# A change to a kernel

A Trainium2 kernel in Tile for eight cores. Each change is traced through the code before it is run; then its result is given, and at the end why.

## The inputs

From the reference program:

~~~python
D_MODEL = 1024
BATCH = 1
SEQ = 2048
DEPTH = 1
M_HEADS = 4
M_QK_DIM = 128
M_V_DIM = 256
M_QK_WIDTH = M_HEADS * M_QK_DIM
M_WIDTH = M_HEADS * M_V_DIM
G_HEADS = 8
G_QK_DIM = 128
G_V_DIM = 128
G_WIDTH = G_HEADS * G_V_DIM
CONV_WIDTH = 4
MIX_WIDTH = M_WIDTH + G_WIDTH
CHUNK = 64
EPS = 1e-6
IN_SPLITS = (M_QK_WIDTH, M_QK_WIDTH, M_WIDTH, M_WIDTH, M_WIDTH, M_HEADS, M_HEADS,
             3 * G_WIDTH, G_WIDTH, G_HEADS, G_HEADS)
IN_COLS = sum(IN_SPLITS)
kernel_name = "hymba_style_mlstm_gdn_hybrid"
_drawn_inputs = setup_float32
def setup_float32(seed: int = 0) -> dict:
    key = jax.random.key(0)
    ks = jax.random.split(key, 13)
    f32 = jnp.float32
    x = jax.random.normal(ks[0], (BATCH, SEQ, D_MODEL), f32)
    attn_norm = 1.0 + 0.02 * jax.random.normal(ks[1], (DEPTH, D_MODEL), f32)
    w_in = jax.random.normal(ks[2], (DEPTH, D_MODEL, IN_COLS), f32) * (D_MODEL ** -0.5)
    m_i_bias = 0.1 * jax.random.normal(ks[3], (DEPTH, M_HEADS), f32)
    m_f_bias = (jnp.linspace(3.0, 6.0, M_HEADS, dtype=f32)[None, :]
                + 0.1 * jax.random.normal(ks[4], (DEPTH, M_HEADS), f32))
    m_out_norm = 1.0 + 0.02 * jax.random.normal(ks[5], (DEPTH, M_WIDTH), f32)
    g_conv = jax.random.normal(ks[6], (DEPTH, CONV_WIDTH, 3 * G_WIDTH), f32) * (CONV_WIDTH ** -0.5)
    g_a_log = jnp.log(jax.random.uniform(ks[7], (DEPTH, G_HEADS), f32, 1.0, 16.0))
    dt = jnp.exp(jax.random.uniform(ks[8], (DEPTH, G_HEADS), f32, np.log(1e-3), np.log(1e-1)))
    g_dt_bias = dt + jnp.log(-jnp.expm1(-dt))
    g_out_norm = 1.0 + 0.02 * jax.random.normal(ks[9], (DEPTH, G_V_DIM), f32)
    w_out = jax.random.normal(ks[10], (DEPTH, MIX_WIDTH, D_MODEL), f32) * (MIX_WIDTH ** -0.5)
    final_norm = 1.0 + 0.02 * jax.random.normal(ks[11], (D_MODEL,), f32)
    return {"x": x, "attn_norm": attn_norm, "w_in": w_in, "m_i_bias": m_i_bias,
            "m_f_bias": m_f_bias, "m_out_norm": m_out_norm, "g_conv": g_conv,
            "g_a_log": g_a_log, "g_dt_bias": g_dt_bias, "g_out_norm": g_out_norm,
            "w_out": w_out, "final_norm": final_norm}
def setup_float32(seed=0):
    import zlib
    import numpy as np
    out = dict(_drawn_inputs(seed))
    spreads = {}
    factors = {'attn_norm': 3.353,
     'm_i_bias': 200.0,
     'm_out_norm': 135.992,
     'g_out_norm': 79.476,
     'final_norm': 22.525}
    for name, (base, spread) in spreads.items():
        noise = np.random.default_rng([zlib.crc32(name.encode()), seed]).standard_normal(out[name].shape)
        drawn = base * np.exp(spread * noise) if base else spread * noise
        out[name] = __import__('jax').numpy.asarray(drawn.astype(out[name].dtype))
    for name, factor in factors.items():
        out[name] = (out[name] * factor).astype(out[name].dtype)
    return out
def setup_inputs():
    return {k: jnp.asarray(v).astype(jnp.bfloat16) for k, v in setup_float32(0).items()}
~~~

## The kernel

This version passes the check below. Parts that the changes do not touch are left out, as marked.

~~~python
import math
from contextlib import ExitStack
import concourse.bass as bass
from concourse import mybir
from concourse.libnrt import PhysicalAddress, logical_to_physical_core_id
from concourse.replica_groups import get_dma_mask_from_physical
F32 = mybir.dt.float32
BF = mybir.dt.bfloat16
I32 = mybir.dt.int32
I16 = mybir.dt.int16
AF = mybir.ActivationFunctionType
OP = mybir.AluOpType
EPS = 1e-6
ALL = [list(range(8))]
LNC = -0.5 * math.log(128.0)
NEG = -1.0e9
def input_shard_spec():
    return {}
def kernel(tc, ins, outs):
    nc = tc.nc
    out = outs[0]
    ctx = ExitStack()
    V, A, G, T, SP = nc.vector, nc.scalar, nc.gpsimd, nc.tensor, nc.sync
    pid = nc.partition_id()
    h = pid // 2
    half = pid % 2
    with ExitStack() as ctx:
        cp = ctx.enter_context(tc.tile_pool(name="const", bufs=1))
        pp = ctx.enter_context(tc.tile_pool(name="psum", bufs=2, space=bass.MemoryType.PSUM))
        def C(shape, dt, name):
            return cp.tile(shape, dt, name=name)
        wp = ctx.enter_context(tc.tile_pool(name="work", bufs=2, reuse_waits="tile"))
        gctx = ExitStack()
        gp = gctx.enter_context(tc.tile_pool(name="grp", bufs=2, reuse_waits="tile"))
        wo = [C([128, 8, 1024], BF, f"wo{i}") for i in range(2)]
        def PS(shape, tag, dt=F32):
            return pp.tile(shape, dt, name=tag, tag=tag, bufs=dict(pp=3, sv=1, ek=2, rec=2)[tag])
        x = ins["x"][0]
        xv = x.rearrange("(j2 q r s) d -> q r j2 s d", j2=2, q=2, r=8)
        xs = [C([128, 1024], BF, f"xs{i}") for i in range(2)]
        for i in range(2):
            for j2 in range(2):
                (A if j2 else SP).dma_start(out=xs[i][j2 * 64 : j2 * 64 + 64, :],
                             in_=xv[i, bass.ds(pid, 1), j2].rearrange("o s d -> (o s) d"))
        gb = wo[1][:, 0, :]
        SP.dma_start(out=gb, in_=ins["attn_norm"][0].partition_broadcast(128))
        win = ins["w_in"][0].rearrange("(k p) c -> p k c", p=128)
        wgt = C([128, 9, 24], BF, "wgt")
        V.memset(wgt[:, 8, :], 0.0)
        SP.dma_start(out=wgt[:, 0:8, 0:8], in_=win[:, :, 4096:4104])
        SP.dma_start(out=wgt[:, 0:8, 8:24], in_=win[:, :, 8200:8216])
        wG = C([128, 8, 512], BF, "wG")
        def load_wg(i):
            base = (5128, 4104, 6152, 7176)[i]
            return SP.dma_start(out=wG[:, :, i * 128 : (i + 1) * 128],
                                in_=win[:, :, bass.ds(pid * 128 + base, 128)])
        for i in range(3):
            load_wg(i)
        gno = C([128, 1], BF, "gno")
        mno = C([128, 2], BF, "mno")
        SP.dma_start(out=gno[:], in_=ins["g_out_norm"].rearrange("o d -> d o"))
        SP.dma_start(out=mno[:], in_=ins["m_out_norm"][0, bass.ds(h * 256, 256)].rearrange("(c p) -> p c", p=128))
        cwT = C([128, 3, 4], BF, "cwT")
        cwv = ins["g_conv"][0].rearrange("t (b c) -> c b t", b=3)
        for i, b in enumerate((1, 0, 2)):
            SP.dma_start(out=cwT[:, i, :], in_=cwv[bass.ds(pid * 128, 128), b, :])
        SP.dma_start(out=wgt[:, 8, 0:4], in_=ins["m_i_bias"][0].partition_broadcast(128))
        SP.dma_start(out=wgt[:, 8, 4:8], in_=ins["m_f_bias"][0].partition_broadcast(128))
        SP.dma_start(out=wgt[:, 8, 16:24], in_=ins["g_dt_bias"][0].partition_broadcast(128))
        alog = C([128, 8], BF, "alog")
        SP.dma_start(out=alog[:], in_=ins["g_a_log"][0].partition_broadcast(128))
        wM = C([128, 8, 1024], BF, "wM")
        wov = ins["w_out"][0].rearrange("(k p) c -> p k c", p=128)
        def behind(trigger, loads):
            for ld in loads:
                tc.add_manual_dep(
                    ld.ins, trigger.ins.name,
                    mybir.DependencyInfo(mybir.DependencyClass.Sync, mybir.DependencyReason.DATA),
                    reason="weights needed later leave the DMA queues to the gather of x",
                )
        def late_loads():
            loads = [load_wg(3)]
            for i, base in ((1, 512), (0, 0)):
                loads.append(SP.dma_start(out=wM[:, :, i * 128 : (i + 1) * 128],
                                          in_=win[:, :, bass.ds(h * 128 + base, 128)]))
            for i, base in enumerate((1024, 2048, 3072)):
                loads.append(SP.dma_start(out=wM[:, :, 256 + i * 256 : 512 + i * 256],
                                          in_=win[:, :, bass.ds(h * 256 + base, 256)]))
            for i in range(4):
                loads.append(SP.dma_start(out=wo[i // 2][:, (i % 2) * 4 : (i % 2) * 4 + 4, :],
                                          in_=wov[:, i * 4 : (i + 1) * 4, :]))
            return loads
        nhalf = C([128, 4], F32, "nhalf")
        V.memset(nhalf[:], -0.5)
        identb = C([128, 128], BF, "identb")
        G.memset(identb[:], 0.0)
        G.affine_select(out=identb[:], in_=identb[:], compare_op=OP.not_equal, fill=1.0, base=0,
                        pattern=[[-1, 128]], channel_multiplier=1)
        srcT = [wo[1][:, 4 + i, :].rearrange("p (j k s) -> p j k s", j=2, k=8) for i in range(2)]
        xnT = C([128, 4, 8, 8, 64], BF, "xnT")
        for i in range(2):
            junk = wo[1][:, 1, :]
            ssx = C([128, 1], F32, f"ssx{i}")
            A.activation(junk, xs[i][:], AF.Square, scale=1.0 / 32.0, accum_out=ssx[:])
            rx = C([128, 1], F32, f"rx{i}")
            V.tensor_scalar(ssx[:], ssx[:], EPS, None, op0=OP.add)
            G.tensor_tensor(rx[:], ssx[:], nhalf[:, 0:1], op=OP.pow)
            xn = wo[1][:, 2 + i, :]
            V.scalar_tensor_tensor(xn, xs[i][:], rx[:], gb, op0=OP.mult, op1=OP.mult)
            tp = PS([128, 8, 128], "sv", BF)
            for k in range(8):
                T.transpose(tp[:, k, :], xn[:, k * 128 : (k + 1) * 128], identb[:])
            tv = tp[:].rearrange("p k (j s) -> p k j s", j=2)
            for jj in range(2):
                (V.tensor_copy if jj == 0 else A.copy)(srcT[i][:, jj], tv[:, :, jj, :])
        warm = PS([128, 512], "pp")
        for _ in range(7):
            T.matmul(warm[:], lhsT=identb[:], rhs=wo[1][:, 4, 0:512], start=True, stop=True)
        with tc.collective(replica_groups=ALL, shared_outs=[xnT[:]], sems=4, stream="x") as cc:
            for j in range(4):
                cc.remote_dma_broadcast_einops(
                    xnT[:, j], srcT[j % 2][:, j // 2],
                    remote_sem=cc.sems[j], repeat="R p k s -> S p k R s",
                )
            behind(cc.triggers[3], late_loads())
            for j in range(4):
                cc.wait_inc(cc.sems[j], 16, acquire=[xnT[:, j]])
        identf = C([128, 128], F32, "identf")
        trif = C([128, 128], F32, "trif")
        onesf = C([128, 128], F32, "onesf")
        onec = C([128, 1], BF, "onec")
        mask2 = C([128, 256], BF, "mask2")
        V.tensor_copy(identf[:], identb[:])
        V.memset(onesf[:], 1.0)
        V.memset(onec[:], 1.0)
        G.affine_select(out=trif[:], in_=onesf[:], compare_op=OP.is_ge, fill=0.0, base=0,
                        pattern=[[1, 128]], channel_multiplier=-1)
        G.memset(mask2[:], 0.0)
        G.affine_select(out=mask2[:, 0:128], in_=mask2[:, 0:128], compare_op=OP.is_gt, fill=NEG, base=0,
                        pattern=[[-1, 128]], channel_multiplier=1)
        G.affine_select(out=mask2[:, 128:256], in_=mask2[:, 128:256], compare_op=OP.is_ge, fill=NEG, base=0,
                        pattern=[[1, 128]], channel_multiplier=-1)
        selm = C([128, 16], BF, "selm")
        V.memset(selm[:], 0.0)
        for b in (0, 32, 64):
            G.affine_select(out=selm[:], in_=selm[:], compare_op=OP.not_equal, fill=1.0, base=-b,
                            pattern=[[-1, 16]], channel_multiplier=1)
        SEL = C([128, 16, 128], BF, "SEL")
        G.tensor_copy(SEL[:], selm[:].unsqueeze(2).to_broadcast([128, 16, 128]))
        pi = C([128, 32], I32, "pi")
        ji = C([128, 32], I32, "ji")
        G.iota(pi[:], pattern=[[0, 32]], base=0, channel_multiplier=1)
        G.iota(ji[:], pattern=[[1, 32]], base=0, channel_multiplier=0)
        V.tensor_scalar(pi[:], pi[:], 31, None, op0=OP.bitwise_and)
        pf = C([128, 32], F32, "pf")
        jf = C([128, 32], F32, "jf")
        V.tensor_copy(pf[:], pi[:])
        V.tensor_copy(jf[:], ji[:])
        low = C([128, 32], F32, "low")
        up = C([128, 32], F32, "up")
# ... lines 161 to 163 left out
        V.tensor_tensor(Ic[:], pf[:], jf[:], op=OP.is_equal)
        V.tensor_tensor(pi[:], pi[:], ji[:], op=OP.bitwise_xor)
        V.tensor_copy(pf[:], pi[:])
        ge = C([128, 6, 32], BF, "ge")
        for l in range(6):
            V.tensor_scalar(ge[:, l, :], pf[:], float(2**l), None, op0=OP.is_ge)
        V.tensor_tensor(ge[:, 0:5, :], ge[:, 0:5, :], ge[:, 1:6, :], op=OP.subtract)
        m0 = C([128, 32], BF, "m0")
        V.tensor_tensor(m0[:], ge[:, 0, :], low[:], op=OP.mult)
        mU = C([128, 5, 32], I16, "mU")
        for l in range(1, 5):
            V.tensor_tensor(mU[:, l, :], ge[:, l, :], up[:], op=OP.mult)
        par = C([128, 8], F32, "par")
        G.iota(ji[:, 0:8], pattern=[[0, 4], [1, 2]], base=0, channel_multiplier=0)
        V.tensor_copy(par[:], ji[:, 0:8])
        hf = C([128, 1], F32, "hf")
        V.tensor_copy(hf[:], par[:, bass.ds(pid, 1)])
        lnc = C([128, 1], F32, "lnc")
        V.memset(lnc[:], LNC)
        lneps = C([128, 1], F32, "lneps")
        V.memset(lneps[:], math.log(EPS))
        diag = C([128, 3, 4, 128], BF, "diag")
        cwf = C([128, 3, 4], F32, "cwf")
        V.tensor_copy(cwf[:], cwT[:])
        for b in range(3):
            for t in range(4):
                V.tensor_scalar(diag[:, b, t, :], identb[:], cwf[:, b, t : t + 1], None, op0=OP.mult)
        gsc = C([128, 1], F32, "gsc")
        V.tensor_scalar(gsc[:], gno[:], 0.5, None, op0=OP.mult)
        msc = C([128, 2], F32, "msc")
        V.tensor_scalar(msc[:], mno[:], 0.25, None, op0=OP.mult)
        xnF = xnT[:].rearrange("p j k r s -> p j k (r s)")
        hpe = T.partition_id() % 2
        def xm(jj, k, lo, n):
            return xnF[:, bass.ds(hpe * 2 + jj, 1), k, lo : lo + n].rearrange("p o f -> p (o f)")
        wg4 = C([128, 9, 4], BF, "wg4")
        V.tensor_copy(wg4[:, :, 0:1], wgt[:, :, bass.ds(h, 1)])
        V.tensor_copy(wg4[:, :, 1:2], wgt[:, :, bass.ds(pid + 8, 1)])
        V.tensor_scalar(wg4[:, :, 2:3], wgt[:, :, bass.ds(h + 4, 1)], -1.0, None, op0=OP.mult)
        V.tensor_copy(wg4[:, :, 3:4], wgt[:, :, bass.ds(pid + 16, 1)])
        coef = C([128, 2], F32, "coef")
        V.memset(coef[:, 0:1], -1.0)
        al1 = C([128, 1], F32, "al1")
        V.tensor_copy(al1[:], alog[:, bass.ds(pid, 1)])
        A.activation(al1[:], al1[:], AF.Exp)
        V.tensor_scalar(coef[:, 1:2], al1[:], -1.0, None, op0=OP.mult)
        gps = PS([128, 16, 4], "rec")
        def gate_mm(g):
            for m in range(4):
                for k in range(8):
                    T.matmul(gps[:, g * 4 + m, :], lhsT=xnF[:, g, k, m * 128 : (m + 1) * 128],
                             rhs=wg4[:, k, :], start=(g == 0 and m == 0 and k == 0), stop=(g == 3 and m == 3 and k == 7),
                             skip_group_check=True)
        pre = C([128, 4, 16], F32, "pre")
        z2 = pre[:, 2:4, :]
        ab = C([128, 2, 16], F32, "ab")
        L2 = C([128, 2, 16], F32, "L2")
# ... lines 221 to 232 left out
        Q = C([128, 5, 16], F32, "Q")
# ... lines 234 to 239 left out
        G.affine_select(out=e127[:], in_=onesf[:], compare_op=OP.is_ge, fill=0.0, base=-127,
                        pattern=[[0, 128]], channel_multiplier=1)
        QH = C([128, 5, 8], F32, "QH")
# ... lines 243 to 253 left out
        RFB = C([128, 2, 128], BF, "RFB")
        RFm = C([128, 128], BF, "RFm")
        RFm2 = RFm[:].unsqueeze(1).to_broadcast([128, 2, 128])
        egq = C([128, 16], F32, "egq")
        def split3(src, i, n):
            V.tensor_copy(S3[:, i, 0:n], src)
            V.tensor_tensor(X32[:, 0:n], src, S3[:, i, 0:n], op=OP.subtract)
            V.tensor_copy(S3[:, i, 32 : 32 + n], X32[:, 0:n])
            V.tensor_tensor(S3[:, i, 64 : 64 + n], X32[:, 0:n], S3[:, i, 32 : 32 + n], op=OP.subtract)
            rps = PS([128, 128], "ek", BF)
            T.transpose(rps[:], S3[:, i, :], identb[:])
            return rps
        def gate_math():
            V.tensor_tensor(pre[:].rearrange("p a c -> p c a"), gps[:],
                            wg4[:, 8, :].unsqueeze(1).to_broadcast([128, 16, 4]), op=OP.add)
            V.scalar_tensor_tensor(ab[:], z2, -1.0, z2, op0=OP.mult, op1=OP.max)
            A.activation(ab[:], ab[:], AF.Exp, scale=-1.0)
            A.activation(ab[:], ab[:], AF.Ln, bias=1.0)
            V.scalar_tensor_tensor(ab[:], z2, 0.0, ab[:], op0=OP.max, op1=OP.add)
            V.tensor_tensor(L2[:], ab[:], coef[:].unsqueeze(2).to_broadcast([128, 2, 16]), op=OP.mult)
            A.activation(beta[:], pre[:, 1, :], AF.Tanh, scale=0.5)
            yield 0, 1800
            cps = PS([128, 2, 32], "ek")
            T.matmul(cps[:, 0, :], lhsT=trif[:], rhs=L2[:].rearrange("p a c -> p (a c)"), start=True, stop=True)
            T.matmul(cps[:, 1, :], lhsT=onesf[:], rhs=L2[:].rearrange("p a c -> p (a c)"), start=True, stop=True)
            V.tensor_copy(cs[:], cps[:])
            yield 400, 500
            rps = split3(gcol, 0, 16)
            A.copy(RFB[:, 1, :], rps[:])
            V.tensor_scalar(RFB[:, 0, :], rps[:], -1.0, None, op0=OP.mult)
            V.tensor_scalar(beta[:], beta[:], 1.0, 0.5, op0=OP.add, op1=OP.mult)
            V.tensor_scalar(nga[:], gcol, -1.0, LNC, op0=OP.mult, op1=OP.add)
            A.activation(eg2[:], cs[:, :, 16:32], AF.Exp)
            V.tensor_tensor(kex[:], gl, gcol, op=OP.subtract)
            A.activation(kex[:], kex[:], AF.Exp)
            A.activation(egq[:], gcol, AF.Exp, bias=lnc[:])
            yield 100, 0
        def stab_math():
            V.tensor_tensor_scan(inc[:], one16[:], cs[:, 1, 0:16], 0.0, op0=OP.mult, op1=OP.add)
            V.tensor_tensor(Q[:, 2, :], inc[:], cs[:, 1, 0:16], op=OP.subtract)
            V.tensor_tensor(Q[:, 2, :], Q[:, 2, :], cs[:, 0, 0:16], op=OP.add)
            V.tensor_tensor(Q[:, 0, :], pre[:, 0, :], Q[:, 2, :], op=OP.subtract)
            yield 0, 500
            ups = PS([16, 128], "ek")
            T.transpose(ups[:], Q[:, 0, :], identf[:])
            V.tensor_tensor_scan(lc[:], ones2[:], ups[:], -1.0e30, op0=OP.mult, op1=OP.max)
            yield 100, 500
            lps = PS([128, 16], "ek")
            T.transpose(lps[:], lc[:], identf[0:16, 0:16])
            V.tensor_copy(lcc[:], lps[:])
            yield 100, 400
            mps = PS([128, 16], "ek")
            T.matmul(mps[:], lhsT=e127[:], rhs=lcc[:], start=True, stop=True)
            V.tensor_tensor_scan(Q[:, 4, :], one16[:], mps[:], 0.0, op0=OP.mult, op1=OP.max)
            V.tensor_copy(Q[:, 3, 1:16], Q[:, 4, 0:15])
            V.tensor_tensor(Q[:, 1, :], lcc[:], Q[:, 3, :], op=OP.max)
            V.tensor_copy(QH[:], Q[:, :, bass.ds(half * 8, 8)])
            V.tensor_tensor(ws, uh, Meh, op=OP.subtract)
            V.tensor_tensor(dcy, Mph, Meh, op=OP.subtract)
            A.activation(wsd[:], wsd[:], AF.Exp)
            V.tensor_scalar(emt[:], Mh, -1.0, None, op0=OP.mult)
            yield 100, 1200
            rps = split3(emt[:], 1, 8)
            A.copy(RFm[:], rps[:])
            A.activation(fin[:], Mph, AF.Exp, scale=-1.0, bias=QH[:, 3, 0:1])
            V.tensor_tensor(emt[:], emt[:], Bh, op=OP.subtract)
            V.tensor_scalar(emt[:], emt[:], 41.0, None, op0=OP.min)
            A.activation(emt[:], emt[:], AF.Exp, scale=2.0, bias=lneps[:])
            V.tensor_scalar(ub[:], uh, LNC, None, op0=OP.add)
            V.tensor_scalar(mpb[:], Mph, LNC, None, op0=OP.add)
            yield 100, 0
# ... lines 325 to 331 left out
        def gdn_kqv(g):
            kqT = gp.tile([128, 4, 2, 128], BF, name="kqT", bufs=4)
            vT = gp.tile([128, 4, 128], BF, name="vT", bufs=4)
            sqs = []
            def proj(b):
                ps = PS([128, 512], "pp")
                for k in range(8):
                    T.matmul(ps[:], lhsT=wG[:, k, b * 128 : (b + 1) * 128],
                             rhs=xnF[:, g, k, :], start=(k == 0), stop=(k == 7))
                    if k == 3:
                        yield 1050, 0
                if g == 0:
                    V.memset(cb[b][:, 0:3], 0.0)
                else:
                    V.tensor_copy(cb[b][:, 0:3], cb[b][:, 512:515])
                A.copy(cb[b][:, 3:515], ps[:])
                yield 1050, 0
            def conv(b):
                p2 = PS([128, 512], "pp")
                for t in range(4):
                    T.matmul(p2[:], lhsT=diag[:, b, t, :], rhs=cb[b][:, t : t + 512],
                             start=(t == 0), stop=(t == 3))
                th = wp.tile([128, 512], BF, name="th")
                A.activation(th[:], p2[:], AF.Tanh, scale=0.5)
                dst = kqT[:, :, b, :] if b < 2 else vT[:]
                V.scalar_tensor_tensor(dst, th[:].rearrange("p (c f) -> p c f", c=4), 1.0,
                                       p2[:].rearrange("p (c f) -> p c f", c=4), op0=OP.add, op1=OP.mult)
                if b < 2:
                    sq = wp.tile([128, 4, 128], BF, name="sq", tag="sq", bufs=2)
                    G.tensor_tensor(sq[:], kqT[:, :, b, :], kqT[:, :, b, :], op=OP.mult)
                    sqs.append(sq)
            def norm2(b, ssq):
                for c in range(4):
                    T.matmul(ssq[:, c : c + 1], lhsT=sqs[b][:, c, :], rhs=onec[:], start=True, stop=True)
            yield from proj(0)
            yield from proj(1)
            conv(0)
            yield 1050, 0
            yield from proj(2)
            conv(1)
            yield 1050, 0
            ssq = PS([128, 4], "rec")
            norm2(0, ssq)
            rk = gp.tile([128, 4], F32, name="rk", bufs=4)
            V.tensor_scalar(rk[:], ssq[:], 4 * EPS, None, op0=OP.add)
            G.tensor_tensor(rk[:], rk[:], nhalf[:], op=OP.pow)
            conv(2)
            yield 1050, 1500
            ssq = PS([128, 4], "rec")
            norm2(1, ssq)
            eq = gp.tile([128, 4], F32, name="eq", bufs=4)
            V.tensor_scalar(eq[:], ssq[:], 4 * EPS, EPS, op0=OP.add, op1=OP.mult)
            st[g].update(kqT=kqT, vT=vT, eq=eq, rk=rk)
            yield 100, 0
        def gdn_z(g):
            zt = gp.tile([128, 4, 128], BF, name="zt", bufs=4)
            zp = PS([128, 4, 128], "pp")
            for c in range(4):
                for k in range(8):
                    T.matmul(zp[:, c, :], lhsT=xnF[:, g, k, c * 128 : (c + 1) * 128],
                             rhs=wG[:, k, 384:512], start=(c == 0 and k == 0), stop=(c == 3 and k == 7),
                             skip_group_check=True)
                yield 540, 0
            th = wp.tile([128, 4, 128], BF, name="thz", tag="th")
            A.activation(th[:], zp[:], AF.Tanh, scale=0.5)
            V.scalar_tensor_tensor(zt[:], th[:], 1.0, zp[:], op0=OP.add, op1=OP.mult)
            st[g]["zt"] = zt
            yield 0, 0
# ... lines 400 to 406 left out
        def blocks(t, b):
            return t[32 * b : 32 * b + 32, :, 32 * b : 32 * b + 32]
        def bc8(m):
            return m.unsqueeze(1).to_broadcast([m.shape[0], 8, 32])
        def gdn_pre(g):
            kqT, vT, rk = st[g]["kqT"], st[g]["vT"], st[g]["rk"]
            u = sup[g // 2]
            if g % 2 == 0:
                u["Np"] = gp.tile([128, 8, 128], BF, name="Np", bufs=2)
            Np = u["Np"]
            o = 4 * (g % 2)
            sc = gp.tile([128, 4, 4], F32, name="sc", bufs=4)
# ... lines 419 to 422 left out
            AT = gp.tile([128, 4, 128], BF, name="AT", bufs=4)
            for c in range(4):
                cc = g * 4 + c
                E = PS([128, 512], "ek")
# ... lines 427 to 431 left out
                EN = wp.tile([128, 128], BF, name="EN")
                EA = wp.tile([128, 128], BF, name="EA")
# ... lines 434 to 440 left out
        def gdn_rows(g):
            kqT, vT, sc, u, o = st[g]["kqT"], st[g]["vT"], st[g]["sc"], sup[g // 2], 4 * (g % 2)
            if g % 2 == 0:
                u["kan"] = gp.tile([128, 8, 128], BF, name="kan", bufs=1)
# ... lines 445 to 448 left out
            EW = wp.tile([128, 4, 128], BF, name="EW", tag="th")
# ... lines 450 to 455 left out
            ke = gp.tile([128, 4, 128], BF, name="ke", bufs=4)
            vb = gp.tile([128, 4, 128], BF, name="vb", bufs=4)
            def bc(a):
                return a.unsqueeze(2).to_broadcast([128, 4, 128])
# ... lines 460 to 464 left out
        def gdn_solve(s_):
            u = sup[s_]
            Np = u["Np"]
            Ra = u["Ra"] = gp.tile([128, 8, 128], BF, name="Ra")
# ... lines 469 to 472 left out
            Tc = gp.tile([128, 8, 32], BF, name="Tc", bufs=1)
            Rc = gp.tile([128, 8, 32], BF, name="Rc", bufs=1)
            Zc = gp.tile([128, 8, 32], BF, name="Zc", bufs=1)
# ... lines 476 to 479 left out
            V.tensor_tensor(Tc[:], Tc[:], bc8(Ic[:]), op=OP.add)
            def expand(dst, src):
                for b in range(4):
                    (G if b % 2 else V).tensor_copy(blocks(dst, b), src[32 * b : 32 * b + 32])
# ... lines 484 to 522 left out
            Z6 = gp.tile([128, 8, 64], BF, name="Z6", bufs=1)
# ... lines 524 to 533 left out
            for i in range(2):
# ... lines 535 to 538 left out
                WTn = gp.tile([128, 4, 128], BF, name="WTn", bufs=3)
# ... lines 540 to 542 left out
        def gdn_rec(g):
            t = st[g]
            y = gp.tile([128, 4, 128], BF, name="y", bufs=1)
            for c in range(4):
# ... lines 547 to 551 left out
                vnb = wp.tile([128, 128], BF, name="vnb")
# ... lines 553 to 561 left out
                ss = wp.tile([128, 1], F32, name="ss")
                jk = wp.tile([128, 128], BF, name="jk", bufs=1)
                A.activation(jk[:], o[:], AF.Square, scale=1.0 / math.sqrt(128.0), accum_out=ss[:])
                t1 = wp.tile([128, 1], F32, name="t1")
# ... lines 566 to 571 left out
            for c in range(4):
                T.transpose(yp[:, c, :], y[:, c, :], identb[:])
            yT = gp.tile([128, 4, 128], BF, name="yT", bufs=1)
            V.tensor_scalar(yT[:], yp[:], gsc[:], None, op0=OP.mult)
            dst = dG[:, g % 2, :, g // 2, :]
            with tc.collective(replica_groups=ALL, shared_outs=[dst], sems=1, stream="g") as cc_:
                inc_ = cc_.remote_dma_broadcast_einops(
                    dst, yT[:].rearrange("p c f -> p (c f)"), remote_sem=cc_.sems[0],
                    rearrange="R p (S f) -> S p R f",
                )
                cc_.wait_inc(cc_.sems[0], inc_, acquire=[dst])
            yield 260, 0
        mqk = C([128, 2, 1024], BF, "mqk")
        v1 = C([128, 8, 258], BF, "v1")
        V.memset(v1[:, :, 256:257], 1.0)
        ksr = C([128, 8, 128], BF, "ksr")
        C32 = [C([128, 257], F32, f"C32_{i}") for i in range(2)]
        V.memset(C32[0][:], 0.0)
        Cb = C([128, 8, 257], BF, "Cb")
        csend = C([128, 257], BF, "csend")
        cin = C([128, 257], F32, "cin")
        yTm = [C([128, 2, 512], BF, "yTm"), ksr[:].rearrange("p (c a) f -> p c (a f)", c=2)]
        dMx = C([128, 2056], BF, "dM")
        cex = dMx[:].rearrange("p (r f) -> p r f", r=8)
        dM = dMx[:, 0:2048].rearrange("p (q c r f) -> p q c r f", q=2, c=2, r=8)
        mq_done = [False] * 8
        def m_state():
            for c in range(8):
                jj, m = divmod(c, 4)
                ps = PS([128, 512], "pp")
                for k in range(8):
                    T.matmul(ps[:], lhsT=xm(jj, k, m * 128, 128), rhs=wM[:, k, 0:512], start=(k == 0), stop=(k == 7))
                    if k == 3:
                        yield 1050, 0
                qk = wp.tile([128, 256], BF, name="qk")
                A.copy(qk[:], ps[:, 0:256])
                A.copy(v1[:, c, 0:256], ps[:, 256:512])
                V.tensor_scalar(ksr[:, c, :], qk[:, 128:256], ws[:, c : c + 1], None, op0=OP.mult)
# ... lines 610 to 622 left out
            with tc.collective(replica_groups=ALL, shared_outs=[cex], sems=1, stream="m") as cc_:
                inc_ = cc_.remote_dma_broadcast_einops(cex, csend[:], remote_sem=cc_.sems[0],
                                                       repeat="R p f -> S p R f")
                cc_.wait_inc(cc_.sems[0], inc_, acquire=[cex])
            yield 0, 4000
            V.tensor_scalar(cin[:], cex[:, bass.ds(h * 2, 1), :].rearrange("p o f -> p (o f)"), hf[:], None,
# ... lines 629 to 633 left out
        def m_gate(c):
# ... lines 635 to 637 left out
            E = PS([128, 384], "ek")
# ... lines 639 to 642 left out
            EP = wp.tile([128, 128], BF, name="EP")
            W = wp.tile([128, 128], BF, name="W")
# ... lines 645 to 655 left out
            th = wp.tile([128, 512], BF, name="thm", tag="th")
            A.activation(th[:], oz[:], AF.Tanh, scale=0.5)
            zt = wp.tile([128, 256], BF, name="ztm")
            V.scalar_tensor_tensor(zt[:], th[:, 256:512], 1.0, oz[:, 256:512], op0=OP.add, op1=OP.mult)
            gate = wp.tile([128, 256], BF, name="gate", bufs=8)
# ... lines 661 to 663 left out
        def m_fin(c):
# ... lines 665 to 671 left out
            ss = wp.tile([128, 1], F32, name="ssm")
            jk = wp.tile([128, 256], BF, name="jkm", bufs=1)
            A.activation(jk[:], num[:, 0:256], AF.Square, scale=1.0 / 16.0, accum_out=ss[:])
            d = wp.tile([128, 2], F32, name="dm")
# ... lines 676 to 678 left out
            ym = wp.tile([128, 256], BF, name="ym")
# ... lines 680 to 687 left out
        def m_half(p):
            for c in range(4 * p, 4 * p + 4):
                yield from m_fin(c)
            dst = dM[:, p]
            with tc.collective(replica_groups=ALL, shared_outs=[dst], sems=1, stream="m") as cc_:
                inc_ = cc_.remote_dma_broadcast_einops(
                    dst, yTm[p][:, :, :], remote_sem=cc_.sems[0],
                    rearrange="R p c (S f) -> S p c R f",
                )
                cc_.wait_inc(cc_.sems[0], inc_, acquire=[dst])
            yield 0, 0
        outv = out[0].rearrange("(j r s) d -> j s r d", j=4, r=8)
        zzs, obs, fnb = [], [], []
# ... lines 701 to 706 left out
        def late_pool():
            gctx.close()
            lp = ctx.enter_context(tc.tile_pool(name="late", bufs=1, reuse_waits="tile"))
            fnb.append(lp.tile([128, 1024], BF, name="fnb"))
            SP.dma_start(out=fnb[0][:], in_=ins["final_norm"][:].partition_broadcast(128))
            for p in range(2):
                zzs.append(lp.tile([128, 1024], F32, name=f"zz{p}"))
                obs.append(lp.tile([128, 1024], BF, name=f"ob{p}"))
            return
            yield
        def out_proj(p):
            zz, ob = zzs[p], obs[p]
            ss = wp.tile([128, 2], F32, name="sso")
            for n in range(2):
                cols = slice(n * 512, (n + 1) * 512)
                ps = PS([128, 512], "pp")
                ops = [(dG[:, p, r].rearrange("p j s -> p (j s)"), 8 + r) for r in range(8)]
                ops += [(dM[:, p, c, 2 * hh : 2 * hh + 2].rearrange("p r s -> p (r s)"), hh * 2 + c)
                        for hh in range(4) for c in range(2)]
                for i, (lhs, k) in enumerate(ops):
                    T.matmul(ps[:], lhsT=lhs, rhs=wo[k // 8][:, k % 8, cols],
                             start=(i == 0), stop=(i == 15))
                    if p == 1 and i == 7:
                        yield 2100, 0
                V.tensor_tensor(zz[:, cols], ps[:], xs[p][:, cols], op=OP.add)
                A.activation(ob[:, cols], zz[:, cols], AF.Square, scale=1.0 / 32.0, accum_out=ss[:, n : n + 1])
                yield 4200, 0
            zf = zz
            V.tensor_tensor(zf[:], zz[:], fnb[0][:], op=OP.mult)
            rs = wp.tile([128, 1], F32, name="rso")
            V.tensor_scalar(rs[:], ss[:, 0:1], ss[:, 1:2], EPS, op0=OP.add, op1=OP.add)
            G.tensor_tensor(rs[:], rs[:], nhalf[:, 0:1], op=OP.pow)
            V.tensor_scalar(ob[:, 0:640], zf[:, 0:640], rs[:], None, op0=OP.mult)
            A.activation(ob[:, 640:1024], zf[:, 640:1024], AF.Copy, scale=rs[:])
            to_rank0(p, ob)
            for j2 in range(2):
                rows = slice(j2 * 64, (j2 + 1) * 64)
                if p == 1:
                    SP.dma_start(out=outv[p + 2 * j2], in_=wM[rows])
                    continue
                SP.dma_start(out=outv[p + 2 * j2][:, 0:4, :],
                             in_=wG[rows].rearrange("p a f -> p (a f)").rearrange("p (r d) -> p r d", r=4))
                for r in range(4, 8):
                    SP.dma_start(out=outv[p + 2 * j2][:, r, :], in_=spots[r][rows])
            yield 0, 0
        def to_rank0(p, ob):
            with tc.collective(replica_groups=ALL, shared_outs=whole[p], sems=1, stream=f"o{p}") as cc_:
                for arm in tc.SwitchCoreId([mybir.EngineType.Pool]):
# ... lines 755 to 764 left out
                    if rank == 0:
                        total = 0
                        for r in range(8):
                            src = logical_to_physical_core_id(first + r, arm.node_id_4)
                            total += bin(get_dma_mask_from_physical(src, phys0)).count("1")
                        cc_.wait_inc(cc_.sems[0], total, acquire=whole[p])
        def chain(*gens):
            for g_ in gens:
                yield from g_() if callable(g_) else g_
        class Task:
            def __init__(self, gen, after=()):
                self.gen, self.after, self.ready, self.done = gen, after, 0.0, False
        def gates_all():
            for g in range(4):
                gate_mm(g)
                yield 700, 0
            yield from gate_math()
        t_g = Task(gates_all())
        t_b = Task(stab_math(), [t_g])
        t_p = [Task(gdn_kqv(g)) for g in range(4)]
        t_z = [Task(gdn_z(g), [t_p[g]]) for g in range(4)]
        t_e = [Task(gdn_pre(g), [t_p[g], t_g]) for g in range(4)]
        t_w = [Task(gdn_rows(g), [t_e[g]]) for g in range(4)]
        t_s = [Task(gdn_solve(s_), t_e[2 * s_ : 2 * s_ + 2]) for s_ in range(2)]
        t_r = [Task(gdn_rec(g), [t_s[g // 2], t_z[g]]) for g in range(4)]
        for g in range(1, 4):
            t_p[g].after = [t_p[g - 1]]
            t_e[g].after.append(t_e[g - 1])
            t_w[g].after.append(t_w[g - 1])
            t_r[g].after.append(t_r[g - 1])
        t_w[2].after.append(t_s[0])
        t_m = Task(m_state(), [t_b, t_p[3]])
        def m_gates():
            for c in range(8):
                while not mq_done[c]:
                    yield 0, 500
                yield from m_gate(c)
        t_mg = Task(m_gates(), [t_b, t_p[3]])
        t_h = [Task(m_half(0), [t_m])]
        t_h.append(Task(m_half(1), [t_m, t_h[0]]))
        def arrival(ns):
            yield 0, ns
        t_l = Task(late_pool(), [t_r[3]])
        t_a = [Task(arrival(4000), [t_h[0], t_r[2]]), Task(arrival(4000), [t_r[3]])]
        t_o = [Task(out_proj(0), [t_l, *t_a])]
        t_o.append(Task(out_proj(1), [t_l, t_h[1], t_o[0]]))
        t_g.after = [t_p[0]]
        order = [t_g, t_r[0], t_r[1], t_r[2], t_r[3], t_s[0], t_s[1], *t_e, t_b, t_p[0], t_p[1], t_w[0], t_w[1], t_p[2], t_w[2], t_w[3], t_p[3],
                 t_z[0], t_z[1], t_m, t_h[0], t_h[1], t_z[2], t_z[3], t_mg, t_l, *t_a, t_o[0], t_o[1]]
        now = 0.0
        while order:
            able = [t for t in order if all(a.done for a in t.after)]
            pick = next((t for t in able if t.ready <= now), None)
            if pick is None:
                pick = min(able, key=lambda t: t.ready)
                now = pick.ready
            step = next(pick.gen, None)
            if step is None:
                pick.done = True
                order.remove(pick)
            else:
                now += step[0]
                pick.ready = now + step[1]
~~~

## The check

Each version is built for the chip and then run in the instruction-level simulator with its race detector on. The run must end, and the outputs must be finite and agree with the reference within bounds. A version can fail by a data race, a semaphore race, a deadlock, NaN or inf, wrong values, a read of memory that it has not written, or a refusal by the build. The simulator fills memory that was never written with NaN and refuses most reads of bytes that still belong to an earlier tile. Tile gives a tile its slot at its first write; tiles of one tag take their slots in the order in which the code first writes them, while other ready work may be reordered; a deadlock over slots is found when the kernel is built. The race detector takes semaphore waits and drains, with what follows from them, as order. Queue order serves between TensorE's matmuls and transposes, except in the row-tile case below; on another engine it does not order a compute instruction's write after an earlier compute instruction's read, whatever the distance. It also counts as data races, when nothing orders them, two engines on one PSUM bank and 32-partition quadrant, reads included; two matmuls from different row tiles of one tiling mode into one bank and quadrant; and two Pool instructions in which different Q7 cores both read or both write the same 16 partitions, the cores being counted from each operand's start partition. A wait on an engine's compute instruction covers its earlier compute instructions. Most reads of SBUF or PSUM bytes last written under another tensor's name are refused, padding included.

## Change 1, to the kernel above

~~~diff
--- before.py
+++ after.py
@@ -38,37 +38,46 @@
         x = ins["x"][0]
         xv = x.rearrange("(j2 q r s) d -> q r j2 s d", j2=2, q=2, r=8)
         xs = [C([128, 1024], BF, f"xs{i}") for i in range(2)]
-        for i in range(2):
-            for j2 in range(2):
-                (A if j2 else SP).dma_start(out=xs[i][j2 * 64 : j2 * 64 + 64, :],
-                             in_=xv[i, bass.ds(pid, 1), j2].rearrange("o s d -> (o s) d"))
+        nhalf = C([128, 4], F32, "nhalf")
+        V.memset(nhalf[:], -0.5)
+        dummy = C([128, 1], F32, "dummy")
+        A.activation(dummy[:], nhalf[:, 0:1], AF.Square)
         gb = wo[1][:, 0, :]
+        def load_x(eng, i, j2):
+            eng.dma_start(out=xs[i][j2 * 64 : j2 * 64 + 64, :],
+                          in_=xv[i, bass.ds(pid, 1), j2].rearrange("o s d -> (o s) d"))
+        load_x(SP, 0, 0)
+        load_x(A, 0, 1)
         SP.dma_start(out=gb, in_=ins["attn_norm"][0].partition_broadcast(128))
+        load_x(A, 1, 1)
+        load_x(SP, 1, 0)
         win = ins["w_in"][0].rearrange("(k p) c -> p k c", p=128)
-        wgt = C([128, 9, 24], BF, "wgt")
-        V.memset(wgt[:, 8, :], 0.0)
-        SP.dma_start(out=wgt[:, 0:8, 0:8], in_=win[:, :, 4096:4104])
-        SP.dma_start(out=wgt[:, 0:8, 8:24], in_=win[:, :, 8200:8216])
+        wgt = C([128, 8, 24], BF, "wgt")
+        bia = C([128, 24], BF, "bia")
+        V.memset(bia[:], 0.0)
         wG = C([128, 8, 512], BF, "wG")
         def load_wg(i):
             base = (5128, 4104, 6152, 7176)[i]
             return SP.dma_start(out=wG[:, :, i * 128 : (i + 1) * 128],
                                 in_=win[:, :, bass.ds(pid * 128 + base, 128)])
-        for i in range(3):
-            load_wg(i)
+        load_wg(0)
+        SP.dma_start(out=wgt[:, :, 0:8], in_=win[:, :, 4096:4104])
+        SP.dma_start(out=wgt[:, :, 8:24], in_=win[:, :, 8200:8216])
         gno = C([128, 1], BF, "gno")
         mno = C([128, 2], BF, "mno")
-        SP.dma_start(out=gno[:], in_=ins["g_out_norm"].rearrange("o d -> d o"))
-        SP.dma_start(out=mno[:], in_=ins["m_out_norm"][0, bass.ds(h * 256, 256)].rearrange("(c p) -> p c", p=128))
         cwT = C([128, 3, 4], BF, "cwT")
         cwv = ins["g_conv"][0].rearrange("t (b c) -> c b t", b=3)
-        for i, b in enumerate((1, 0, 2)):
-            SP.dma_start(out=cwT[:, i, :], in_=cwv[bass.ds(pid * 128, 128), b, :])
-        SP.dma_start(out=wgt[:, 8, 0:4], in_=ins["m_i_bias"][0].partition_broadcast(128))
-        SP.dma_start(out=wgt[:, 8, 4:8], in_=ins["m_f_bias"][0].partition_broadcast(128))
-        SP.dma_start(out=wgt[:, 8, 16:24], in_=ins["g_dt_bias"][0].partition_broadcast(128))
         alog = C([128, 8], BF, "alog")
-        SP.dma_start(out=alog[:], in_=ins["g_a_log"][0].partition_broadcast(128))
+        def early_loads():
+            loads = [load_wg(1)]
+            for i, b in enumerate((1, 0, 2)):
+                loads.append(SP.dma_start(out=cwT[:, i, :], in_=cwv[bass.ds(pid * 128, 128), b, :]))
+            loads.append(load_wg(2))
+            loads.append(SP.dma_start(out=bia[:, 0:4], in_=ins["m_i_bias"][0].partition_broadcast(128)))
+            loads.append(SP.dma_start(out=bia[:, 4:8], in_=ins["m_f_bias"][0].partition_broadcast(128)))
+            loads.append(SP.dma_start(out=bia[:, 16:24], in_=ins["g_dt_bias"][0].partition_broadcast(128)))
+            loads.append(SP.dma_start(out=alog[:], in_=ins["g_a_log"][0].partition_broadcast(128)))
+            return loads
         wM = C([128, 8, 1024], BF, "wM")
         wov = ins["w_out"][0].rearrange("(k p) c -> p k c", p=128)
         def behind(trigger, loads):
@@ -80,6 +89,8 @@
                 )
         def late_loads():
             loads = [load_wg(3)]
+            loads.append(SP.dma_start(out=gno[:], in_=ins["g_out_norm"].rearrange("o d -> d o")))
+            loads.append(SP.dma_start(out=mno[:], in_=ins["m_out_norm"][0, bass.ds(h * 256, 256)].rearrange("(c p) -> p c", p=128)))
             for i, base in ((1, 512), (0, 0)):
                 loads.append(SP.dma_start(out=wM[:, :, i * 128 : (i + 1) * 128],
                                           in_=win[:, :, bass.ds(h * 128 + base, 128)]))
@@ -90,14 +101,13 @@
                 loads.append(SP.dma_start(out=wo[i // 2][:, (i % 2) * 4 : (i % 2) * 4 + 4, :],
                                           in_=wov[:, i * 4 : (i + 1) * 4, :]))
             return loads
-        nhalf = C([128, 4], F32, "nhalf")
-        V.memset(nhalf[:], -0.5)
         identb = C([128, 128], BF, "identb")
         G.memset(identb[:], 0.0)
         G.affine_select(out=identb[:], in_=identb[:], compare_op=OP.not_equal, fill=1.0, base=0,
                         pattern=[[-1, 128]], channel_multiplier=1)
         srcT = [wo[1][:, 4 + i, :].rearrange("p (j k s) -> p j k s", j=2, k=8) for i in range(2)]
         xnT = C([128, 4, 8, 8, 64], BF, "xnT")
+        tvs = []
         for i in range(2):
             junk = wo[1][:, 1, :]
             ssx = C([128, 1], F32, f"ssx{i}")
@@ -106,25 +116,64 @@
             V.tensor_scalar(ssx[:], ssx[:], EPS, None, op0=OP.add)
             G.tensor_tensor(rx[:], ssx[:], nhalf[:, 0:1], op=OP.pow)
             xn = wo[1][:, 2 + i, :]
-            V.scalar_tensor_tensor(xn, xs[i][:], rx[:], gb, op0=OP.mult, op1=OP.mult)
-            tp = PS([128, 8, 128], "sv", BF)
+            tp = PS([128, 8, 128], "ek" if i else "sv", BF)
+            tv = tp[:].rearrange("p k (j s) -> p k j s", j=2)
+            for kh in range(2):
+                cols = slice(kh * 512, kh * 512 + 512)
+                ks = slice(kh * 4, kh * 4 + 4)
+                V.scalar_tensor_tensor(xn[:, cols], xs[i][:, cols], rx[:], gb[:, cols], op0=OP.mult, op1=OP.mult)
+                for k in range(4 * kh, 4 * kh + 4):
+                    T.transpose(tp[:, k, :], xn[:, k * 128 : (k + 1) * 128], identb[:])
+                A.copy(srcT[i][:, 0, ks], tv[:, ks, 0, :])
+            tvs.append(tv)
+        for i in range(2):
+            V.tensor_copy(srcT[i][:, 1], tvs[i][:, :, 1, :])
+        par = C([128, 8], F32, "par")
+        ji = C([128, 32], I32, "ji")
+        G.iota(ji[:, 0:8], pattern=[[0, 4], [1, 2]], base=0, channel_multiplier=0)
+        V.tensor_copy(par[:], ji[:, 0:8])
+        hf = C([128, 1], F32, "hf")
+        V.tensor_copy(hf[:], par[:, bass.ds(pid, 1)])
+        rm = C([128, 2], F32, "rm")
+        G.memset(rm[:], 0.0)
+        G.affine_select(out=rm[:], in_=rm[:], compare_op=OP.is_ge, fill=1.0, base=63,
+                        pattern=[[0, 2]], channel_multiplier=-1)
+        V.tensor_tensor(rm[:, 0:1], rm[:, 0:1], hf[:], op=OP.is_equal)
+        V.tensor_scalar(rm[:, 1:2], rm[:, 0:1], -1.0, None, op0=OP.mult)
+        gps = PS([128, 4, 24], "rec")
+        for j in range(4):
             for k in range(8):
-                T.transpose(tp[:, k, :], xn[:, k * 128 : (k + 1) * 128], identb[:])
-            tv = tp[:].rearrange("p k (j s) -> p k j s", j=2)
-            for jj in range(2):
-                (V.tensor_copy if jj == 0 else A.copy)(srcT[i][:, jj], tv[:, :, jj, :])
+                T.matmul(gps[:, j, :], lhsT=srcT[j % 2][:, j // 2, k, :].unsqueeze(1).to_broadcast([128, 2, 64]),
+                         rhs=wgt[:, k, :], start=(j == 0 and k == 0), stop=(j == 3 and k == 7), skip_group_check=True)
+        gsnd = C([128, 8, 4, 4], F32, "gsnd")
+        grcv = C([128, 8, 16], F32, "grcv")
+        gst = gps[:].rearrange("p j c -> p c j")
+        gs2 = gsnd[:].rearrange("p (a b) j c -> p a b j c", b=2)
+        for c, (lo, w) in enumerate(((0, 0), (8, 0), (4, 1), (16, 0))):
+            if c in (0, 2):
+                src, dst = gst[:, lo : lo + 4].unsqueeze(2).to_broadcast([128, 4, 2, 4]), gs2[:, :, :, :, c]
+            else:
+                src, dst = gst[:, lo : lo + 8], gsnd[:, :, :, c]
+            V.tensor_scalar(dst, src, rm[:, w : w + 1], None, op0=OP.mult)
         warm = PS([128, 512], "pp")
-        for _ in range(7):
+        for _ in range(3):
             T.matmul(warm[:], lhsT=identb[:], rhs=wo[1][:, 4, 0:512], start=True, stop=True)
-        with tc.collective(replica_groups=ALL, shared_outs=[xnT[:]], sems=4, stream="x") as cc:
-            for j in range(4):
-                cc.remote_dma_broadcast_einops(
-                    xnT[:, j], srcT[j % 2][:, j // 2],
-                    remote_sem=cc.sems[j], repeat="R p k s -> S p k R s",
-                )
-            behind(cc.triggers[3], late_loads())
-            for j in range(4):
-                cc.wait_inc(cc.sems[j], 16, acquire=[xnT[:, j]])
+        with tc.collective(replica_groups=ALL, shared_outs=[xnT[:], grcv[:]], sems=6, stream="x") as cc:
+            sends = [(xnT[:, 0, 0:4], srcT[0][:, 0, 0:4]), (xnT[:, 0, 4:8], srcT[0][:, 0, 4:8]), None]
+            sends += [(xnT[:, j], srcT[j % 2][:, j // 2]) for j in range(1, 4)]
+            incs = []
+            for i, snd in enumerate(sends):
+                if snd is None:
+                    incs.append(cc.remote_dma_broadcast_einops(
+                        grcv[:], gsnd[:].rearrange("p r j c -> p (r j c)"), remote_sem=cc.sems[i],
+                        rearrange="R p (S f) -> S p R f"))
+                else:
+                    incs.append(cc.remote_dma_broadcast_einops(
+                        snd[0], snd[1], remote_sem=cc.sems[i], repeat="R p k s -> S p k R s"))
+            behind(cc.triggers[0], early_loads())
+            behind(cc.triggers[4], late_loads())
+            for i, snd in enumerate(sends):
+                cc.wait_inc(cc.sems[i], incs[i], acquire=[grcv[:] if snd is None else snd[0]])
         identf = C([128, 128], F32, "identf")
         trif = C([128, 128], F32, "trif")
         onesf = C([128, 128], F32, "onesf")
@@ -148,7 +197,6 @@
         SEL = C([128, 16, 128], BF, "SEL")
         G.tensor_copy(SEL[:], selm[:].unsqueeze(2).to_broadcast([128, 16, 128]))
         pi = C([128, 32], I32, "pi")
-        ji = C([128, 32], I32, "ji")
         G.iota(pi[:], pattern=[[0, 32]], base=0, channel_multiplier=1)
         G.iota(ji[:], pattern=[[1, 32]], base=0, channel_multiplier=0)
         V.tensor_scalar(pi[:], pi[:], 31, None, op0=OP.bitwise_and)
@@ -173,11 +221,6 @@
         mU = C([128, 5, 32], I16, "mU")
         for l in range(1, 5):
             V.tensor_tensor(mU[:, l, :], ge[:, l, :], up[:], op=OP.mult)
-        par = C([128, 8], F32, "par")
-        G.iota(ji[:, 0:8], pattern=[[0, 4], [1, 2]], base=0, channel_multiplier=0)
-        V.tensor_copy(par[:], ji[:, 0:8])
-        hf = C([128, 1], F32, "hf")
-        V.tensor_copy(hf[:], par[:, bass.ds(pid, 1)])
         lnc = C([128, 1], F32, "lnc")
         V.memset(lnc[:], LNC)
         lneps = C([128, 1], F32, "lneps")
@@ -196,24 +239,17 @@
         hpe = T.partition_id() % 2
         def xm(jj, k, lo, n):
             return xnF[:, bass.ds(hpe * 2 + jj, 1), k, lo : lo + n].rearrange("p o f -> p (o f)")
-        wg4 = C([128, 9, 4], BF, "wg4")
-        V.tensor_copy(wg4[:, :, 0:1], wgt[:, :, bass.ds(h, 1)])
-        V.tensor_copy(wg4[:, :, 1:2], wgt[:, :, bass.ds(pid + 8, 1)])
-        V.tensor_scalar(wg4[:, :, 2:3], wgt[:, :, bass.ds(h + 4, 1)], -1.0, None, op0=OP.mult)
-        V.tensor_copy(wg4[:, :, 3:4], wgt[:, :, bass.ds(pid + 16, 1)])
+        b4 = C([128, 4], F32, "b4")
+        V.tensor_copy(b4[:, 0:1], bia[:, bass.ds(h, 1)])
+        V.memset(b4[:, 1:2], 0.0)
+        V.tensor_scalar(b4[:, 2:3], bia[:, bass.ds(h + 4, 1)], -1.0, None, op0=OP.mult)
+        V.tensor_copy(b4[:, 3:4], bia[:, bass.ds(pid + 16, 1)])
         coef = C([128, 2], F32, "coef")
         V.memset(coef[:, 0:1], -1.0)
         al1 = C([128, 1], F32, "al1")
         V.tensor_copy(al1[:], alog[:, bass.ds(pid, 1)])
         A.activation(al1[:], al1[:], AF.Exp)
         V.tensor_scalar(coef[:, 1:2], al1[:], -1.0, None, op0=OP.mult)
-        gps = PS([128, 16, 4], "rec")
-        def gate_mm(g):
-            for m in range(4):
-                for k in range(8):
-                    T.matmul(gps[:, g * 4 + m, :], lhsT=xnF[:, g, k, m * 128 : (m + 1) * 128],
-                             rhs=wg4[:, k, :], start=(g == 0 and m == 0 and k == 0), stop=(g == 3 and m == 3 and k == 7),
-                             skip_group_check=True)
         pre = C([128, 4, 16], F32, "pre")
         z2 = pre[:, 2:4, :]
         ab = C([128, 2, 16], F32, "ab")
@@ -264,8 +300,12 @@
             T.transpose(rps[:], S3[:, i, :], identb[:])
             return rps
         def gate_math():
-            V.tensor_tensor(pre[:].rearrange("p a c -> p c a"), gps[:],
-                            wg4[:, 8, :].unsqueeze(1).to_broadcast([128, 16, 4]), op=OP.add)
+            gr2 = grcv[:].rearrange("p (a b) f -> p b a f", b=2)
+            V.tensor_tensor(gr2[:, 0], gr2[:, 0], gr2[:, 1], op=OP.add)
+            gr3 = gr2[:, 0].rearrange("p a (j c) -> p a j c", c=4)
+            pre4 = pre[:].rearrange("p c (j a) -> p c a j", a=4)
+            for c in range(4):
+                V.tensor_scalar(pre4[:, c], gr3[:, :, :, c], b4[:, c : c + 1], None, op0=OP.add)
             V.scalar_tensor_tensor(ab[:], z2, -1.0, z2, op0=OP.mult, op1=OP.max)
             A.activation(ab[:], ab[:], AF.Exp, scale=-1.0)
             A.activation(ab[:], ab[:], AF.Ln, bias=1.0)
@@ -730,9 +770,9 @@
                         yield 2100, 0
                 V.tensor_tensor(zz[:, cols], ps[:], xs[p][:, cols], op=OP.add)
                 A.activation(ob[:, cols], zz[:, cols], AF.Square, scale=1.0 / 32.0, accum_out=ss[:, n : n + 1])
+                V.tensor_tensor(zz[:, cols], zz[:, cols], fnb[0][:, cols], op=OP.mult)
                 yield 4200, 0
             zf = zz
-            V.tensor_tensor(zf[:], zz[:], fnb[0][:], op=OP.mult)
             rs = wp.tile([128, 1], F32, name="rso")
             V.tensor_scalar(rs[:], ss[:, 0:1], ss[:, 1:2], EPS, op0=OP.add, op1=OP.add)
             G.tensor_tensor(rs[:], rs[:], nhalf[:, 0:1], op=OP.pow)
@@ -774,12 +814,7 @@
         class Task:
             def __init__(self, gen, after=()):
                 self.gen, self.after, self.ready, self.done = gen, after, 0.0, False
-        def gates_all():
-            for g in range(4):
-                gate_mm(g)
-                yield 700, 0
-            yield from gate_math()
-        t_g = Task(gates_all())
+        t_g = Task(gate_math())
         t_b = Task(stab_math(), [t_g])
         t_p = [Task(gdn_kqv(g)) for g in range(4)]
         t_z = [Task(gdn_z(g), [t_p[g]]) for g in range(4)]
@@ -808,8 +843,7 @@
         t_a = [Task(arrival(4000), [t_h[0], t_r[2]]), Task(arrival(4000), [t_r[3]])]
         t_o = [Task(out_proj(0), [t_l, *t_a])]
         t_o.append(Task(out_proj(1), [t_l, t_h[1], t_o[0]]))
-        t_g.after = [t_p[0]]
-        order = [t_g, t_r[0], t_r[1], t_r[2], t_r[3], t_s[0], t_s[1], *t_e, t_b, t_p[0], t_p[1], t_w[0], t_w[1], t_p[2], t_w[2], t_w[3], t_p[3],
+        order = [t_r[0], t_r[1], t_r[2], t_r[3], t_s[0], t_s[1], *t_e, t_g, t_b, t_p[0], t_p[1], t_w[0], t_w[1], t_p[2], t_w[2], t_w[3], t_p[3],
                  t_z[0], t_z[1], t_m, t_h[0], t_h[1], t_z[2], t_z[3], t_mg, t_l, *t_a, t_o[0], t_o[1]]
         now = 0.0
         while order:
~~~

### Trace

1. Hunks in order.
- `nhalf` and its memset move up. A new `dummy` [128,1] is written by an ACT Square. The `x` loads are re-queued over SP and ACT.
- `wgt` shrinks to [128,8,24], and the bias row becomes `bia` [128,24].
- `early_loads` (wG blocks 1 and 2, cwT, biases, alog) waits on `cc.triggers[0]`. `gno` and `mno` join `late_loads`, now behind `cc.triggers[4]`.
- The normalisation is halved over columns. `tp` uses tag "sv" for i=0 and "ek" for i=1, and the j2=1 copies come after both.
- `par`, `ji` and `hf` move up. `rm` [128,2] is new. `gps` is [128,4,24] on "rec", `gsnd` is [128,8,4,4], `grcv` is [128,8,16]. Warm matmuls drop from 7 to 3.
- The "x" collective has six sends, six semaphores and two shared outputs.
- `wg4` becomes `b4`; `gate_mm` and `gates_all` go; `gate_math` reads `grcv`.
- The `fnb` product moves inside the column loop. The task order changes.

2. Loads. SP and ACT between them issue (0,0), (0,1), (1,1), (1,0): all four 64-row pieces of `xs`. `wgt[:, :, 0:8]` and `8:24` together fill 24 columns for all eight k, before the collective. `V.memset(bia[:], 0.0)` precedes the three bias DMAs in trace order, and Tile tracks that write-after-write. Columns 8:16 stay zero and written. `dummy` has no reader, and its input `nhalf` is set first.

3. Could `A.copy` collide with the transposes in one PSUM bank? For i=0, kh=0, transposes k=0..3 write `tp`, then `A.copy(srcT[i][:, 0, ks], tv[:, ks, 0, :])` reads it, while k=4..7 write the same 2 KiB bank. Tile serialises same-bank accesses by two engines, so k=4 follows the copy. The kh=1 copy on ACT and the later `V.tensor_copy(srcT[i][:, 1], ...)` touch one bank too and get the same ordering. Shapes: [128,4,64] on both sides of the ACT copy, [128,8,64] for V. A bf16 transpose overwrites its own columns whatever its bits, and a cleared bit leaves data, so the halves keep each other's values. All of `srcT[0]` and `srcT[1]` is written.

4. Slots. PSUM is 3+1+2+2 = 8 banks, as before. "sv" holds tp0 and one of the two "ek" slots holds tp1 until the V copies. Nothing those copies need is another "ek" tile, so there is no cycle. `gps` takes one "rec" slot and frees after four V reads, ahead of any `ssq`.

5. Gate matmul. `lhsT=srcT[j % 2][:, j // 2, k, :].unsqueeze(1).to_broadcast([128, 2, 64])` gives K=128 and M=2*64=128, with a zero step in dim 1. `rhs` is [128,24] and the output is [128,24]. Is a 3-D stationary with a zero step legal? An operand is an address plus step/count pairs, and only dim 0 must be the partition row; later dims are free element steps. A zero step also lies within the range given for fast weight load. The printed passing matmuls flatten their operands, so a builder restriction to 2-D cannot be excluded from the printed lines; no stated rule forbids it.

6. Accumulation bits. Only j=0, k=0 has `start`. As the Trainium skill's PSUM page states, that clears the whole bank on the quadrants written, here all four. The first matmul of j=1 lands on columns 24..47 with bits clear, so it overwrites, then k=1..7 add. j=3 uses columns 72..95 the same way. The groups use disjoint columns, and TensorE keeps issue order. Sums are right.

7. Mask. Iota pattern `[[0, 4], [1, 2]]` yields 0,1,0,1,..., so `hf` = pid%2. `affine_select` keeps 0 where 63-p >= 0 and fills 1 for p>=64. Equality with `hf` gives 1 exactly on the half of this core's parity. `rm[:, 1:2]` is its negative. `ji` is rewritten whole later, after V's read, which Tile tracks; then `jf` and the xor still see 0..31.

8. `gsnd`. For c=0: source `gst[:, 0:4]` [128,4,4] becomes [128,4,2,4], destination `gs2[..., 0]` [128,4,2,4]; destination rank a*2+b receives head a, matching h=pid//2. c=1: columns 8..15, one per rank. c=2: columns 4..7 with the negative mask. c=3: columns 16..23. These match the old `wg4` columns h, pid+8, -(h+4), pid+16. Every one of 128 elements per partition is written. One PSUM input on VectorE is allowed, and three free dims fit the four-dimensional layout.

9. Sends. Indices 0 and 1 split xnT group 0 into k 0:4 and 4:8; index 2 sends `gsnd` as 128 = 8*16 with `R p (S f) -> S p R f` into [p,8,16]; indices 3..5 send j=1,2,3. Each has its own semaphore and waits its own returned `incs[i]`. The acquires cover all of xnT and grcv. Could one wait be met by another send? No: one send per semaphore, each waited at its full increment.

10. Trigger order and overwriting. Trigger 4 is j=2, so late loads may be released before trigger 5, whose source is `srcT[1][:, 1]` inside `wo[1][:, 5]`. Does the load of `wo[1][:, 4:8]` overtake that read? `late_loads()` is traced after all six sends, so the source read is in the tile's access history and the load gets a write-after-read dependency in addition to the manual one. The same history covers the gate and warm matmuls and the `gb`, `junk` and `xn` rows. How the collective accounts its source read is not printed; the manual edge is described as queue relief, not as protection.

11. Deadlock? Trigger 0 needs srcT[0] half zero, hence `xs`, `gb` and `identb`; none is behind a trigger. Trigger 2 needs wgt, hf and rm, all earlier. SP then holds early and late loads in trace order behind triggers 0 and 4. V's reads of cwT, gno and alog come after the sends in the trace, and nothing feeding a trigger reads them. No cycle.

12. `gate_math`. `gr2[:, 0]` and `gr2[:, 1]` are ranks 2a and 2a+1; for tile a, p<64 comes from 2a and p>=64 from 2a+1, the other addend being zero. This equals xnF's order r*64+s with 128-token tiles. The in-place sum has an identical access pattern and follows the acquire. `pre4` maps (j a) with a=4 to index j*4+a, the old g*4+m. b4 supplies m_i, 0, -m_f, g_dt: the old row 8. Each loop trip is [128,4,4] on both sides.

13. Tasks. `t_g` now has an empty `after`; it is able at time 0, and `t_b` and `t_e` still wait on it. The removed `gate_mm` carried waits on xnT for the gates; the new data waits on grcv instead, while `gdn_kqv` reads xnT under its own acquires.

14. `out_proj`. ACT squares `zz[:, cols]` before V overwrites it with the `fnb` product; Tile orders this read and write. The sum of squares still uses the unscaled value, and `zf` equals the old product.

15. Space grows about 1 KiB per partition; the total cannot be formed from the printed lines.

16. Weighing: no value, ordering or slot fault was found. The riskiest new access is the load of `wo[1]` released by trigger 4 while send 5 may still read; tracing it after all sends closes it. Next is the zero-step stationary, permitted by the operand encoding. The unseen parts in m_state, to_rank0 and others hold no changed line. The forecast is a pass, with some doubt over builder checks.

Verdict before the run: it passes the check (chance of passing: 78 in 100).

### Result

The version was refused by the build.

~~~text
AssertionError: matmul: the stationary operand (lhsT) lowers to [[8192, 128], [0, 2], [1, 64]], which must be a [K, M] pattern with exactly one free dimension (got 3 dims including the partition dim); slice or rearrange lhsT so its free dims merge (the compiler back end: "RHS AP can only have one free dimension")
~~~

## Trying a fix

The message refuses the new gate matmul. Its `lhsT=srcT[j % 2][:, j // 2, k, :].unsqueeze(1).to_broadcast([128, 2, 64])` lies in `wo[1]`, whose row is 8*1024 = 8192 elements, hence `[8192, 128]`. The broadcast gives `[0, 2]` and the tokens give `[1, 64]`. Steps 0 and 1 cannot merge, while a stationary operand may have exactly one free dimension. Step 5 of the trace left this restriction open and then weighed it as allowed. A repair can supply both copies of the 64 tokens as 128 adjacent columns, so that both partition halves of `gps` are filled. `wM` is idle until the late loads: its row j holds 8*2*64 = 1024 elements, exactly one doubled slice. No extra space is needed. The other printed stationaries have one free dimension.

~~~diff
--- before.py
+++ after.py
@@ -143,6 +143,8 @@
         gps = PS([128, 4, 24], "rec")
         for j in range(4):
+            V.tensor_copy(wM[:, j, :].rearrange("p (k b s) -> p k b s", k=8, b=2),
+                          srcT[j % 2][:, j // 2].unsqueeze(2).to_broadcast([128, 8, 2, 64]))
             for k in range(8):
-                T.matmul(gps[:, j, :], lhsT=srcT[j % 2][:, j // 2, k, :].unsqueeze(1).to_broadcast([128, 2, 64]),
+                T.matmul(gps[:, j, :], lhsT=wM[:, j, k * 128 : (k + 1) * 128],
                          rhs=wgt[:, k, :], start=(j == 0 and k == 0), stop=(j == 3 and k == 7), skip_group_check=True)
         gsnd = C([128, 8, 4, 4], F32, "gsnd")
~~~

Each stationary becomes [128, 128] with step 1, and the copy has three free dimensions on each side. The late loads of `wM` are traced after the matmuls, so Tile makes them wait for those reads; they then rewrite all 1024 columns of every row. Nothing before the gate matmuls waits for these loads, so no cycle arises. The remaining risk is a second refusal or race in the new sends or in `gsnd`, and about 1 KiB of added tiles. Chance of passing: 76 in 100.

The patched version was refused by the build.

~~~text
ValueError: Not enough space for pool "grp" with 46 kb per partition, max_allocated=0 in MemoryType.SB. There was 45.125 kb per partition left
Pool allocated at kernel.py:34
~~~

### A second try, on top of the first

The refusal of the stationary operand is gone, so the first cause was right; a space fault that it hid now shows. Pool "grp" wants 46 kb per partition and 45.125 kb is left, so 0.875 kb, or 896 bytes, is missing. The first patch added no tile. The change did: `gsnd` is 8*4*4*4 = 512 bytes and `grcv` 8*16*4 = 512, while `dummy`, `bia`, `rm` and `b4` are paid for by the smaller `wgt` and the removed `wg4`. Step 15 of the trace left this total open. A repair can give back both 512-byte tiles; one alone is not enough. `cin` and `C32[1]`, float32 with 257 columns each, serve only `m_state`, which follows `gate_math` through `t_b`. Their first 128 columns can hold `grcv` and `gsnd` until then.

~~~diff
--- before.py
+++ after.py
@@ -148,6 +148,8 @@
                 T.matmul(gps[:, j, :], lhsT=wM[:, j, k * 128 : (k + 1) * 128],
                          rhs=wgt[:, k, :], start=(j == 0 and k == 0), stop=(j == 3 and k == 7), skip_group_check=True)
-        gsnd = C([128, 8, 4, 4], F32, "gsnd")
-        grcv = C([128, 8, 16], F32, "grcv")
+        C32 = [C([128, 257], F32, f"C32_{i}") for i in range(2)]
+        cin = C([128, 257], F32, "cin")
+        gsnd = C32[1][:, 0:128].rearrange("p (r j c) -> p r j c", r=8, j=4)
+        grcv = cin[:, 0:128].rearrange("p (r f) -> p r f", r=8)
         gst = gps[:].rearrange("p j c -> p c j")
         gs2 = gsnd[:].rearrange("p (a b) j c -> p a b j c", b=2)
@@ -628,9 +630,7 @@
         V.memset(v1[:, :, 256:257], 1.0)
         ksr = C([128, 8, 128], BF, "ksr")
-        C32 = [C([128, 257], F32, f"C32_{i}") for i in range(2)]
         V.memset(C32[0][:], 0.0)
         Cb = C([128, 8, 257], BF, "Cb")
         csend = C([128, 257], BF, "csend")
-        cin = C([128, 257], F32, "cin")
         yTm = [C([128, 2, 512], BF, "yTm"), ksr[:].rearrange("p (c a) f -> p c (a f)", c=2)]
         dMx = C([128, 2056], BF, "dM")
~~~

Moving both buffers frees 1024 bytes against 896 missing, so about 46.125 kb is left for 46. The later write of `cin[:]` follows the gate reads in the trace, and the first state write to `C32[1]`, likely in left-out lines, waits for the send's read. Both views keep unit-step runs of 64 bytes or more. The margin is only 128 bytes, and a fault in the collective or a race may still be hidden, since no version has reached the simulator. Chance of passing: 75 in 100.

The patched version passed the check.

The run confirms both cures under the simulator; the patched version was not run on a chip. The broadcast stationary and the missing space are mended, and all six sends stay. Four V copies now precede the gate matmuls, and the `wM` loads must follow those matmuls. That `cin` and `C32[1]` "serve only `m_state`" rests partly on left-out lines. "No version has reached the simulator" is false: the kernel before the change passed.

## Why change 1 failed

Two rules decide. The first is that a stationary operand must lower to one free dimension; it comes from the builder's message, which quotes the compiler back end. Where the inner step is 1 and neither has size 1, two free dimensions merge only if the outer step equals the length of the inner run, here 64. Before the change, `gate_mm` took plain slices of 128 adjacent columns.

The second is that the const pool's tiles and the other pools share one partition's space: two tiles of 512 bytes added to "const" come out of what is left for "grp". Before the change neither tile existed, and the pool fitted. Both buffers now lie in tiles that the kernel already holds and first writes later.

The trace in hindsight. Step 5 met the deciding line and closed it wrongly. It asked "Is a 3-D stationary with a zero step legal?" and answered from the general encoding of SBUF operands, then from "no stated rule forbids it", although it had noted that the passing matmuls use flat operands. An encoding that can hold several steps does not show that the builder accepts them for a stationary operand. The printed code hinted at the limit: `xm` ends in `.rearrange("p o f -> p (o f)")`, which flattens a size-1 dimension before the result serves as `lhsT`, and `out_proj` flattens its stationaries with `"p j s -> p (j s)"` and `"p r s -> p (r s)"`. Step 5 also called the zero step within the fast-weight-load range; that range concerns speed and not legality.

Step 15 saw the growth of about 1 KiB and rightly said that the total could not be formed. Step 16 then found no "slot fault" and kept its doubt for builder checks, without counting the open total as a risk. It also ranked the `wo[1]` load above the stationary; the patched version leaves that load as it was and passes.

To carry over. When a change gives a matmul's stationary operand a broadcast or rearranged view, write out its step and count pairs and check that the free dimensions merge into one; a zero-step repeat before a run of 64 cannot. When the change also adds const tiles and the space left cannot be counted, keep that as a risk, and look for a tile not yet in use that can hold them.
